# A change to a kernel

A Trainium2 kernel in raw Bass. Each change is traced through the code before it is run; then its result is given, and at the end why.

## The inputs

From the reference program:

~~~python
D_MODEL = 1024
BATCH = 1
SEQ = 256
DEPTH = 2
N_MIXERS = 2
N_RET_LAYERS = (DEPTH + N_MIXERS - 1) // N_MIXERS
N_SB_LAYERS = DEPTH // N_MIXERS
PLE_DIM = 256
D_FF = 2816
FFN_RES_WEIGHT = 0.5
RET_HEADS = 4
RET_DK = D_MODEL // RET_HEADS
RET_QK = RET_HEADS * RET_DK
RET_DV = 2 * RET_DK
RET_V = RET_HEADS * RET_DV
RET_IN = 2 * RET_QK + 2 * RET_V
RET_CHUNK = 128
ROPE_BASE = 10000.0
GN_EPS = 1e-5
SB_HEADS = 8
SB_DH = D_MODEL // SB_HEADS
SB_WIDTH = SB_HEADS * SB_DH
SB_IN = 3 * SB_WIDTH
SB_BLOCK = 128
N_NORMS = 8
RMS_EPS = 1e-6
CONV_WIDTH = D_MODEL
CONV_K = 3
N_HEADS = 16
HEAD_DIM = D_MODEL // N_HEADS
ATTN_WIDTH = N_HEADS * HEAD_DIM
MOBA_BLOCK = 256
MOBA_TOPK = 3
Q_CHUNK = 64
N_CONV_LAYERS = (DEPTH + 1) // 2
N_ATTN_LAYERS = DEPTH // 2
EPS = 1e-6
NEG = -1e30
_drawn_inputs = setup_inputs
def setup_inputs(seed=0):
    out = dict(first_inputs(seed))
    for name, value in second_inputs(seed + 1).items():
        if name != "x":
            out[name + "_2"] = value
    return out
def setup_inputs(seed=0):
    import zlib
    import numpy as np
    out = dict(_drawn_inputs(seed))
    spreads = {}
    factors = {'norm_g_2': 5.584, 'q_norm_g_2': 8.0, 'k_norm_g_2': 8.0}
    for name, (base, spread) in spreads.items():
        noise = np.random.default_rng([zlib.crc32(name.encode()), seed]).standard_normal(out[name].shape)
        drawn = base * np.exp(spread * noise) if base else spread * noise
        out[name] = __import__('jax').numpy.asarray(drawn.astype(out[name].dtype))
    for name, factor in factors.items():
        out[name] = (out[name] * factor).astype(out[name].dtype)
    return out
~~~

## The kernel

This version passes the check below. Parts that the changes do not touch are left out, as marked.

~~~python
from contextlib import ExitStack
import numpy as np
import concourse.bass as bass
from concourse import mybir
F32 = mybir.dt.float32
F32R = mybir.dt.float32r
I32 = mybir.dt.int32
ACT = mybir.ActivationFunctionType
ALU = mybir.AluOpType
AX_X = mybir.AxisListType.X
P = 128
SEQ = 256
NT = SEQ // P
D = 1024
DC = D // P
COLS = 512
# ... lines 17 to 22 stand in the diff
FI = F // FB
FC = F // P
# ... lines 25 to 28 left out
MH, MDH = 16, 64
NEG = -1e30
TWO_PI = 2.0 * np.pi
UPAD = SEQ + 2
# ... lines 33 to 35 left out
RW_QK, RW_QKR, RW_QKT, RW_V, RW_G = 0, 1024, 2048, 3072, 4096
RW_P, RW_Y, RW_GN, RW_DECAY, RW_ROPE = 5120, 5504, 6528, 7040, 7296
# ... lines 38 to 47 stand in the diff
           ("tri", P), ("ones", P), ("dist", 384)]
CONST_AT = {}
# ... lines 50 to 54 left out
def constants():
    c = np.zeros((P, CONST_COLS), np.float32)
    r = np.arange(P)
    def put(name, a):
        lo, hi = CONST_AT[name]
# ... lines 60 to 95 left out
        self.slots = n * per_block if kind == "in" else n
        self.groups = 2 * n if kind == "in" else 4
        self.window = 0 if kind == "in" else (4 if n == 8 else 6)
def make_plan():
    phases, slot, group, used, act, dve = {}, 0, 0, 0, BANKS, BANKS
    release = {}
    for row in phase_list():
        p = Phase(*row)
        p.slot0, p.group0, p.act0, p.dve0 = slot, group, act, dve
# ... lines 105 to 112 left out
        slot += p.slots
        group += p.groups
        act += p.act * p.groups
        dve += p.dve * p.groups
# ... lines 117 to 122 stand in the diff
    return sum(k for _, k in Y_WRITES[:at])
def ret_turned(head, i, y=False):
# ... lines 125 to 139 left out
        at = order.index(q)
# ... lines 141 to 145 left out
def build(nc, x, p_in, positions, norm_gains, ffn_w_gate, ffn_w_up, ffn_w_down, ret_w_in, ret_gn_gain,
          ret_w_out, sb_w_in, sb_w_out, ple_w_gate, ple_w_proj, norm_g_2, conv_w_in_2, conv_w_2,
          conv_w_out_2, attn_w_in_2, q_norm_g_2, k_norm_g_2, attn_w_out_2, consts, out):
    with ExitStack() as ctx:
# ... lines 150 to 157 left out
        x_hi = sb("x_hi", [P, DC, SEQ], F32R)
        x_lo = sb("x_lo", [P, DC, SEQ], F32R)
        y_hi = sb("y_hi", [P, FC, SEQ], F32R)
# ... lines 161 to 163 left out
        post_gain = sb("post_gain", [P, D])
        fg = sb("fg", [P, NT, 2, COLS])
# ... lines 166 to 168 left out
        ident = sb("ident", [P, P])
        gains_a = sb("gains_a", [P, P])
        gains_b = sb("gains_b", [P, 42])
        neg_half = sb("neg_half", [P, 16])
        stat = sb("stat", [P, 136])
        work = sb("work", [P, WORK])
        sums = [ctx.enter_context(nc.psum_tensor(f"sums{i}", [P, COLS], F32)) for i in range(BANKS)]
        turn = [ctx.enter_context(nc.psum_tensor(f"turn{i}", [P, COLS], F32)) for i in range(4)]
# ... lines 177 to 194 left out
        act_read, dve_read = sem("act_read"), sem("dve_read")
# ... lines 196 to 201 left out
        x_hi_made, x_lo_made = sem("x_hi_made"), sem("x_lo_made")
# ... lines 203 to 205 left out
        y_hi_made, y_lo_made = sem("y_hi_made"), sem("y_lo_made")
        p_turned, p_hi_made, p_lo_made = sem("p_turned"), sem("p_hi_made"), sem("p_lo_made")
        gated, gated_sq, fg_made = sem("gated"), sem("gated_sq"), sem("fg_made")
        trig_step, trig_made, angle_made = sem("trig_step"), sem("trig_made"), sem("angle_made")
        out_sent = sem("out_sent")
        mx = {n: sem("mx_" + n) for n in (
            "roped", "rope_step", "turned", "flat", "scores", "weights", "mixed", "stats", "gn_r",
            "gn_step", "gate", "y", "y_step")}
        sbs = {n: sem("sb_" + n) for n in ("turned", "flat", "z", "log", "act_step", "dve_step", "loss", "rem", "a", "o")}
# ... lines 215 to 221 stand in the diff
        pre_gain = {}
        for name, (layer, j) in {"start": (0, 0), "down0": (0, 2), "ret_out": (0, 4), "down1": (0, 6),
                                 "ple_gate0": (1, 0), "down2": (1, 2), "sb_out": (1, 4), "down3": (1, 6)}.items():
            pre_gain[name] = gains_a[:, (layer * 8 + j) * 8:(layer * 8 + j) * 8 + 8]
        pre_gain["ple_gate1"] = gains_b[:, 0:8]
# ... lines 227 to 230 left out
        def lin(value, step, j):
            return value if j is None else j * step + value
        def wait_slot_free(eng, n, j=None):
            if n >= RING:
                kind, value = RELEASE[n - RING]
                if kind == "used":
# ... lines 237 to 242 stand in the diff
                if n >= RAW:
                    sp.wait_ge(lo_made, lin(n - RAW + 1, RING, j))
                for dst, src in parts:
                    sp.dma_start(dst, src).then_inc(raw_loaded[n % RAW], 16)
# ... lines 247 to 286 left out
            def in_weights(name, w, cols, between=None):
                ph = PHASES[name]
                for b, col in enumerate(cols):
                    if b == 2 and between:
                        between()
                    for s in range(ph.per_block):
                        plain(ph.slot0 + b * ph.per_block + s, w, SC * s, col)
# ... lines 294 to 329 left out
            for layer in range(2):
# ... lines 331 to 339 left out
                in_weights(f"ple_proj{layer}", ple_w_proj[layer], [0, COLS])
                out_weights(f"ple_gate{layer}", ple_w_gate[layer], lambda: load_post(f"ple_gate{layer}"))
            in_weights("conv_in", conv_w_in_2[0], [i * D + COLS * half for half in range(2) for i in (1, 2, 0, 3)])
            out_weights("conv_out", conv_w_out_2[0])
            def load_dist():
# ... lines 345 to 351 stand in the diff
                sp.dma_start(out[0, t * P:(t + 1) * P, :], h[:, t, :]).then_inc(out_sent, 16)
            sp.wait_ge(out_sent, 16 * NT)
        @block.tensor
        def _(pe):
            def products(bank, t, n, j, c0, hi, lo, first, last, sign):
                pe.wait_ge(lo_made, lin(n + 1, RING, j))
                rows = slice(t * P, (t + 1) * P)
                for c in range(SC):
# ... lines 360 to 363 left out
                    mm = pe.matmul(bank[:, :], b, wh, start=False, stop=(last and c == SC - 1), skip_group_check=True)
                if sign is not None:
                    mm.then_inc(sign, 1)
            def wait_bank(ph, m, j=None, start=None):
                if j is None:
                    pe.wait_ge(act_read, reads_before(ph, m, True))
                    pe.wait_ge(dve_read, reads_before(ph, m, False))
# ... lines 371 to 381 stand in the diff
                    if hook and s == per - 2:
                        hook()
            def turn_h(b, t):
                for q in range(2):
                    if b == 0:
                        pe.wait_ge(x_loaded, 16 * NT)
                    else:
                        pe.wait_ge(h_new, 4 * (b - 1) + 2 * t + q + 1)
                    for c in range(4):
                        mm = pe.transpose(turn[2 * t + q][:, c * P:(c + 1) * P],
                                          h[:, t, (4 * q + c) * P:(4 * q + c + 1) * P], ident[:, :])
                    mm.then_inc(h_turned, 1)
            def wait_x(b, t):
                pe.wait_ge(x_lo_made, 4 * b + 2 * t + 2)
# ... lines 396 to 404 stand in the diff
                ph = PHASES[name]
                ws = ph.slots - ph.window
# ... lines 407 to 418 left out
                for s in range(ws):
                    for t in range(NT):
                        part(s, t)
                    if s in hooks:
                        hooks[s]()
# ... lines 424 to 432 stand in the diff
                        mm = pe.transpose(turn[0][:, c * SEQ + t * P:c * SEQ + (t + 1) * P],
                                          work[:, 512 + t * FB + c * P:512 + t * FB + (c + 1) * P], ident[:, :])
# ... lines 435 to 444 stand in the diff
                        pe.wait_ge(dve_read, lin(ph.dve0 + 2 * s + 2, 4, j))
                        turn_hidden(s)
                        group(ph, 3 + 2 * s, x_hi, x_lo, j)
                def last_hidden():
                    pe.wait_ge(dve_read, ph.dve0 + 2 * FI)
                    turn_hidden(FI - 1)
                    if f % 2:
                        pe.wait_ge(p_loaded, 32 * (f // 2 + 1))
                        for c in range(2):
                            for t in range(NT):
                                mm = pe.transpose(turn[1][:, c * SEQ + t * P:c * SEQ + (t + 1) * P],
                                                  work[:, 1024 + 256 * t + c * P:1024 + 256 * t + (c + 1) * P], ident[:, :])
                        mm.then_inc(p_turned, 1)
                def rows(count):
                    return lambda: pe.wait_ge(y_lo_made, count)
# ... lines 460 to 468 left out
            def ret_turn_qk(hd):
                pe.wait_ge(mx["roped"], 2 * hd + 2)
                pe.wait_ge(y_lo_made, y_base("ret") + 2 * hd)
                for i in range(2):
                    for c in range(2):
                        for t in range(NT):
                            mm = pe.transpose(turn[i][:, c * SEQ + t * P:c * SEQ + (t + 1) * P],
# ... lines 476 to 478 left out
            def ret_scores(hd):
# ... lines 480 to 484 left out
                for kb in range(2):
                    lo = kb * P
                    for c in range(2):
                        mm = pe.matmul(turn[2][:, kb * SEQ:kb * SEQ + SEQ - lo], k[:, c, lo:lo + P], q[:, c, lo:SEQ],
# ... lines 489 to 498 left out
            def ret_turn_y(hd):
                pe.wait_ge(mx["y"], 2 * hd + 2)
                for i in range(2):
                    for c in range(2):
                        for t in range(NT):
                            mm = pe.transpose(turn[i][:, c * SEQ + t * P:c * SEQ + (t + 1) * P],
# ... lines 505 to 507 left out
            hooks = {}
# ... lines 509 to 530 left out
            def sb_turn(which, half, base):
                pe.wait_ge(act_read, PHASES["sb_in"].act0 + base)
                for i in range(2):
                    for hd in range(2):
                        for t in range(NT):
                            mm = pe.transpose(turn[2 * which + i][:, hd * SEQ + t * P:hd * SEQ + (t + 1) * P],
# ... lines 537 to 539 left out
            def sb_z(hd):
                half, k = hd // 4, hd % 4
                pe.wait_ge(sbs["flat"], 4 * half + 4)
                qT = work[:, SW_QT + k * SEQ:SW_QT + (k + 1) * SEQ]
                kT = work[:, SW_KT + k * SEQ:SW_KT + (k + 1) * SEQ]
# ... lines 545 to 571 left out
            hooks = {
# ... lines 573 to 580 left out
            out_proj("sb_out", 6, y_hi, y_lo,
                     {0: lambda: pe.wait_ge(y_lo_made, yb2 + 4), 4: lambda: pe.wait_ge(y_lo_made, yb2 + 6),
                      6: lambda: pe.wait_ge(y_lo_made, yb2 + 8)},
# ... lines 584 to 586 left out
            def cv_turn(which, half):
                pe.wait_ge(cv["mul"], 4 * half + 2 * which + 2)
                if half:
                    pe.wait_ge(cv["flat"], 2) if which == 0 else pe.wait_ge(cv["y"], 4)
                for i in range(2):
                    for c in range(2):
                        for t in range(NT):
                            at = (CW_C if which == 0 else CW_B) + t * 512 + (2 * i + c) * P
# ... lines 595 to 601 stand in the diff
                      6: lambda: pe.wait_ge(y_lo_made, yb3 + 8)}, {1: lambda: cv_turn(1, 1)})
# ... lines 603 to 608 stand in the diff
                            mm = pe.transpose(turn[2 * which + i][:, c * SEQ + t * P:c * SEQ + (t + 1) * P],
                                              work[:, at + t * 512 + (2 * i + c) * P:at + t * 512 + (2 * i + c + 1) * P],
                                              ident[:, :])
# ... lines 612 to 623 stand in the diff
            def mb_turn_p(hd):
# ... lines 625 to 674 stand in the diff
            pool.wait_ge(const_made, 1)
            step = [0]
            def rsqrt(dst, src, tmp, scale, eps, sign):
                k = src.shape[-1]
                pool.tensor_scalar(tmp, src, scale, eps, ALU.mult, ALU.add).then_inc(pool_step, 1)
                step[0] += 1
                pool.wait_ge(pool_step, step[0])
                pool.tensor_tensor(dst, tmp, neg_half[:, 0:k], ALU.pow).then_inc(sign, 1)
# ... lines 683 to 714 left out
        def _(act):
# ... lines 716 to 726 left out
            def split_to(n):
                while split_next[0] < min(n, SLOTS):
                    split(split_next[0])
                    split_next[0] += 1
            def x_part(b, t):
# ... lines 732 to 735 left out
                act.wait_ge(h_new, 4 * (b - 1) + 2 * t + 2) if b else act.wait_ge(x_loaded, 16 * NT)
                squared(h_squared, 2 * b + t + 1)
                act.activation(junk[:, :], h[:, t, :], ACT.Square, accum_out=h_sq[:, t:t + 1]).then_inc(h_squared, 1)
            def squares(name, t):
                ph = PHASES[name]
                for n in range(2):
                    act.wait_ge(sums_done, ph.group0 + 2 * t + n + 1)
                    squared(act_read, ph.act0 + 2 * t + n + 1)
                    act.activation(junk[:, 0:COLS], sums[(ph.group0 + 2 * t + n) % BANKS][:, :], ACT.Square,
                                   accum_out=f_sq[:, 2 * t + n:2 * t + n + 1]).then_inc(act_read, 1)
            def out_phase(name, b, late, read):
                ph = PHASES[name]
                base, free = ph.slot0, ph.slot0 + ph.slots - ph.window + RING
                split_to(min(base + RING + 1, free))
                for fn in late:
                    fn()
# ... lines 752 to 760 stand in the diff
                act.wait_ge(sums_done, ph.group0 + m + 1)
                kw = dict(scale=r_in[:, m % 2:m % 2 + 1]) if scaled else {}
                act.activation(dst, sums[(ph.group0 + m) % BANKS][:, :], func, **kw).then_inc(act_read, 1)
# ... lines 764 to 767 left out
            def ffn(f, b):
                ph = PHASES[f"ffn_in{f}"]
                def silu(m, j=None):
# ... lines 771 to 774 left out
                    act.activation(work[:, t * FB:(t + 1) * FB], sums[(ph.group0 + m) % BANKS][:, 0:FB], ACT.Silu,
                                   scale=r_in[:, t:t + 1]).then_inc(act_read, 1)
# ... lines 777 to 818 left out
            for hd in range(RH):
                m = 6 * hd
                for t in range(NT):
# ... lines 822 to 825 left out
                    dst = work[:, RW_QK + t * 512:RW_QK + (t + 1) * 512]
# ... lines 827 to 918 left out
            s0 = ph.slot0
# ... lines 920 to 958 left out
            def cv_y_hi(half):
                for c in range(4):
                    act.wait_ge(cv["y"], 4 * half + c + 1)
                    act.activation(y_hi[:, 4 * half + c, :], work[:, CW_Y + c * SEQ:CW_Y + (c + 1) * SEQ],
                                   ACT.Copy).then_inc(y_hi_made, 1)
            for m in range(16):
                half, i, t = m // 8, (m % 8) // 2, m % 2
                if half and t == 0:
# ... lines 967 to 982 stand in the diff
            out_phase("conv_out", 9, [lambda: cv_y_hi(1)], None)
            ph = PHASES["moba_in"]
            b = 9
            start(ph, b)
            for t in range(NT):
                act.wait_ge(r_in_made, 2 * b + t + 1)
# ... lines 989 to 1007 stand in the diff
                    act.activation(sm[:, 0:2], sm[:, 0:2], ACT.Copy, scale=-(MDH ** -0.5)).then_inc(mb["negmax"], 1)
                    act.wait_ge(mb["negmax"], hd + 1)
                    for t in range(NT):
# ... lines 1011 to 1047 stand in the diff
            def split(n, j=None):
                dve.wait_ge(hi_made, lin(n + 1, RING, j))
# ... lines 1050 to 1052 left out
            def split_to(n):
                while split_next[0] < min(n, SLOTS):
                    split(split_next[0])
                    split_next[0] += 1
# ... lines 1057 to 1068 left out
            def gain_rows(name, t):
                ph = PHASES[name]
                dve.wait_ge(post_loaded, 16 * (post_order.index(name) + 1))
                for n in range(2):
                    dve.wait_ge(act_read, ph.act0 + 2 * t + n + 1)
                    dve.tensor_tensor(fg[:, t, n, :], sums[(ph.group0 + 2 * t + n) % BANKS][:, :],
                                      post_gain[:, n * COLS:(n + 1) * COLS], ALU.mult).then_inc(dve_read, 1)
            def add_normed(name, b, t, ready):
                ready()
                dve.wait_ge(r_post_made, 2 * post_order.index(name) + t + 1)
                for q in range(2):
                    dve.scalar_tensor_tensor(out=h[:, t, q * COLS:(q + 1) * COLS], in0=fg[:, t, q, :],
                                             scalar=r_post[:, t:t + 1], in1=h[:, t, q * COLS:(q + 1) * COLS],
                                             op0=ALU.mult, op1=ALU.add).then_inc(h_new, 1)
            def out_phase(name, b, late, first, then):
                ph = PHASES[name]
                base, free = ph.slot0, ph.slot0 + ph.slots - ph.window + RING
                split_to(min(base + RING + 1, free))
                for fn in late:
                    fn()
# ... lines 1089 to 1099 stand in the diff
                out_phase(name, b, late, lambda t: gain_rows(name, t),
                          lambda t: add_normed(name, b, t, lambda: dve.wait_ge(dve_read, ph.dve0 + 2 * t + 2)))
# ... lines 1102 to 1105 left out
            def ffn(f, b):
                ph = PHASES[f"ffn_in{f}"]
                def hidden(m, j=None):
                    t = m % 2
                    dve.wait_ge(act_read, lin(ph.act0 + m + 1, 4, j))
# ... lines 1111 to 1142 left out
            def angles():
                dve.wait_ge(c_loaded, 16 * 4)
                steps = [0]
                def step(ins):
                    steps[0] += 1
                    ins.then_inc(trig_step, 1)
                    dve.wait_ge(trig_step, steps[0])
# ... lines 1150 to 1229 left out
            def y_lo_of(bank, base, k, width=2):
                dve.wait_ge(y_hi_made, base)
                dve.tensor_tensor(y_lo[:, k:k + width, :], bank.rearrange("p (c t) -> p c t", c=width),
                                  y_hi[:, k:k + width, :].bitcast(F32), ALU.subtract).then_inc(y_lo_made, 1)
# ... lines 1234 to 1278 left out
            s0 = ph.slot0
# ... lines 1280 to 1302 left out
            ffn(3, 6)
            ple(1, 7)
# ... lines 1305 to 1346 stand in the diff
                def then(t):
                    for n in range(2):
                        dve.wait_ge(sums_done, ph.group0 + 2 * t + n + 1)
                        cols = slice(n * COLS, (n + 1) * COLS)
# ... lines 1351 to 1357 stand in the diff
            def mb_norm(which, half):
                k = 2 * half + which
                at = (MW_Q, MW_K)[which]
# ... lines 1361 to 1367 stand in the diff
                    mb_steps[0] += 1
                    dve.wait_ge(mb["sq_step"], mb_steps[0])
                    dve.tensor_reduce(qk_sq[:, 8 * t:8 * t + 8], sq.rearrange("p (h d) -> p h d", h=8), AX_X, ALU.add).then_inc(mb["sq"], 1)
                for t in range(NT):
                    rows = work[:, at + t * 512:at + (t + 1) * 512].rearrange("p (h d) -> p h d", h=8)
                    dve.wait_ge(mb["r"], k + 1)
                    dve.tensor_tensor(rows, rows, qk_r[:, 8 * t:8 * t + 8].unsqueeze(2).to_broadcast([P, 8, MDH]),
                                      ALU.mult).then_inc(mb["normed"], 1)
            def mb_finish(hd):
                half = hd // 8
# ... lines 1378 to 1394 stand in the diff
                    dve.wait_ge(mask_loaded, 32)
                    dve.wait_ge(mb["s"], hd + 1)
                    if hd >= 2:
                        dve.wait_ge(mb["pt"], hd - 1)
                    dve.scalar_tensor_tensor(out=work[:, at:at + 384], in0=work[:, MW_DIST:MW_DIST + 384],
                                             scalar=-slope * MDH ** 0.5, in1=turn[hd % 2][:, 0:384],
                                             op0=ALU.mult, op1=ALU.add).then_inc(mb["t"], 1)
# ... lines 1402 to 1434 stand in the diff
INPUTS = ["x", "p", "positions", "norm_gains", "ffn_w_gate", "ffn_w_up", "ffn_w_down", "ret_w_in", "ret_gn_gain",
          "ret_w_out", "sb_w_in", "sb_w_out", "ple_w_gate", "ple_w_proj", "norm_g_2", "conv_w_in_2", "conv_w_2",
          "conv_w_out_2", "attn_w_in_2", "q_norm_g_2", "k_norm_g_2", "attn_w_out_2"]
# ... lines 1438 to 1451 left out
~~~

## The check

Each version is built for the chip and then run in the instruction-level simulator with its race detector on. The run must end, and the outputs must be finite and agree with the reference within bounds. A version can fail by a data race, a semaphore race, a deadlock, NaN or inf, wrong values, a read of memory that it has not written, or a refusal by the build. The simulator fills memory that was never written with NaN and refuses most reads of bytes that still belong to an earlier tile. The race detector takes semaphore waits and drains, with what follows from them, as order. Queue order serves between TensorE's matmuls and transposes, except in the row-tile case below; on another engine it does not order a compute instruction's write after an earlier compute instruction's read, whatever the distance. It also counts as data races, when nothing orders them, two engines on one PSUM bank and 32-partition quadrant, reads included; two matmuls from different row tiles of one tiling mode into one bank and quadrant; and two Pool instructions in which different Q7 cores both read or both write the same 16 partitions, the cores being counted from each operand's start partition. A wait on an engine's compute instruction covers its earlier compute instructions. Most reads of SBUF or PSUM bytes last written under another tensor's name are refused, padding included.

## Change 1, to the kernel above

~~~diff
--- before.py
+++ after.py
@@ -17,6 +17,7 @@
 SC = 2
 RING = 8
 RAW = 4
+TURN_AHEAD = 2
 BANKS = 4
 F = 2816
 FB = 256
@@ -38,10 +39,9 @@
 SW_QK, SW_V, SW_QT, SW_KT, SW_HEAD = 0, 1024, 2048, 3072, 4096
 SW_MASK, SW_NEG, SW_TRI, SW_ONES = 7168, 7552, 7936, 8064
 CW_C, CW_X, CW_B, CW_Z, CW_U = 0, 1024, 2048, 3072, 4096
-CW_TMP = CW_U + 4 * UPAD
-CW_Y = CW_TMP + 512
-MW_Q, MW_V, MW_Z, MW_QT, MW_KT, MW_HEAD = 0, 1024, 2048, 3072, 4096, 5120
-MW_DIST, MW_K, MW_SQ = 6700, 7084, 8108
+CW_Y = CW_U + 4 * UPAD
+MW_Q, MW_K, MW_V, MW_Z, MW_QT, MW_KT = 0, 1024, 2048, 3072, 4096, 5120
+MW_HEAD, MW_DIST, MW_SQ = 6144, 7680, 8064
 AW_FREQ, AW_POS, AW_ANGLE, AW_K, AW_KH = 1536, 1664, 1792, 2048, 2304
 WORK = 8700
 _WIDTHS = [("ident", P), ("inv_freq", P), ("decay", RH * SEQ), ("sb_mask", 384), ("sb_neg", 384),
@@ -117,6 +117,7 @@
         phases[p.name] = p
     return phases, release, slot
 PHASES, RELEASE, SLOTS = make_plan()
+MOBA_BLOCKS = [(0, 0), (1, 0), (0, 1), (1, 1), (2, 0), (2, 1), (3, 0), (3, 1)]
 Y_WRITES = [("ffn0", FI), ("ret", 2 * RH), ("ffn1", FI), ("ffn2", FI), ("sb", SH), ("ffn3", FI), ("conv", DC), ("moba", 4)]
 def y_base(name):
     at = [n for n, _ in Y_WRITES].index(name)
@@ -215,7 +216,7 @@
         cv = {n: sem("cv_" + n) for n in ("mul", "turned", "flat", "step", "y", "pad")}
         mb = {n: sem("mb_" + n) for n in (
             "sq", "sq_step", "r", "normed", "turned", "flat", "s", "t", "max", "negmax", "exp",
-            "pt", "pt_flat", "o", "recip", "y", "y_turned")}
+            "pt", "pt_flat", "o", "recip", "rows", "gated", "y_turned")}
         block = ctx.enter_context(nc.Block())
         boundaries = ["start", "down0", "ret_out", "down1", "ple_gate0", "down2", "sb_out", "down3",
                       "ple_gate1", "conv_out"]
@@ -237,6 +238,16 @@
                     eng.wait_ge(slot_used, lin(value, 6, j))
                 else:
                     eng.wait_ge(sums_done, lin(value, 4, j))
+        def mb_transposed(half):
+            if half == 0:
+                return work[:, MW_QT:MW_QT + 1024], work[:, MW_KT:MW_KT + 1024]
+            rows = fg[:, :, :, :].rearrange("p t q n -> p (t q n)")
+            return rows[:, 0:1024], rows[:, 1024:2048]
+        def mb_values(half):
+            rows = post_gain[:, :] if half else work[:, MW_V:MW_V + 1024]
+            return rows.rearrange("p (t n) -> p t n", t=2)
+        def mb_y_bank(half, i):
+            return turn[0] if (half, i) == (1, 1) else turn[3]
         @block.sync
         def _(sp):
             def load_slot(n, parts, j=None):
@@ -345,7 +356,7 @@
                 sp.wait_ge(cv["y"], DC)
                 sp.dma_start(work[:, MW_DIST:MW_DIST + 384],
                              consts[:, CONST_AT["dist"][0]:CONST_AT["dist"][1]]).then_inc(mask_loaded, 16)
-            in_weights("moba_in", attn_w_in_2[0], [i * D + COLS * half for half in range(2) for i in range(4)], load_dist)
+            in_weights("moba_in", attn_w_in_2[0], [i * D + COLS * half for i, half in MOBA_BLOCKS], load_dist)
             out_weights("moba_out", attn_w_out_2[0])
             for t in range(NT):
                 sp.wait_ge(h_new, 4 * len(boundaries) - 4 + 2 * t + 2)
@@ -371,11 +382,13 @@
                 else:
                     pe.wait_ge(act_read, lin(ph.act0 + ph.act * (m - 3), 4 * ph.act, j))
                     pe.wait_ge(dve_read, lin(ph.dve0 + ph.dve * (m - 3), 4 * ph.dve, j))
-            def group(ph, m, hi, lo, j=None, hook=None):
+            def group(ph, m, hi, lo, j=None, hook=None, new_x=None):
                 wait_bank(ph, m, j)
                 t, per = m % 2, ph.per_block
                 for s in range(per):
                     n = ph.slot0 + (m // 2) * per + s
+                    if new_x is not None:
+                        pe.wait_ge(x_lo_made, 4 * new_x + 2 * t + (2 * s) // per + 1)
                     last = s == per - 1
                     sign = sums_done if last else (slot_used if t == 1 else None)
                     products(sums[(ph.group0 + m) % BANKS], t, n, j, SC * s, hi, lo, s == 0, last, sign)
@@ -396,9 +409,8 @@
             def in_proj(name, b, hooks):
                 ph = PHASES[name]
                 for m in range(ph.groups):
-                    if m < 2:
-                        wait_x(b, m)
-                    group(ph, m, x_hi, x_lo, hook=(lambda: turn_h(b, 1)) if m == 0 else None)
+                    group(ph, m, x_hi, x_lo, hook=(lambda: turn_h(b, 1)) if m == 0 else None,
+                          new_x=b if m < 2 else None)
                     if m in hooks:
                         hooks[m]()
             def out_proj(name, b, hi, lo, waits, hooks):
@@ -424,9 +436,9 @@
                 for s in range(ws, ph.slots):
                     part(s, 0)
                 for s in range(ws, ph.slots):
+                    if s == ph.slots - TURN_AHEAD and b is not None:
+                        turn_h(b, 0)
                     part(s, 1)
-                    if s == ph.slots - 2 and b is not None:
-                        turn_h(b, 0)
             def turn_hidden(i):
                 for c in range(2):
                     for t in range(NT):
@@ -435,10 +447,8 @@
                 mm.then_inc(hid_turned, 1)
             def ffn(f, b):
                 ph = PHASES[f"ffn_in{f}"]
-                wait_x(b, 0)
-                group(ph, 0, x_hi, x_lo, hook=lambda: turn_h(b, 1))
-                wait_x(b, 1)
-                group(ph, 1, x_hi, x_lo)
+                group(ph, 0, x_hi, x_lo, hook=lambda: turn_h(b, 1), new_x=b)
+                group(ph, 1, x_hi, x_lo, new_x=b)
                 with pe.Fori(0, (FI - 1) // 2) as j:
                     for s in range(2):
                         group(ph, 2 + 2 * s, x_hi, x_lo, j)
@@ -595,7 +605,7 @@
                             mm = pe.transpose(turn[2 * which + i][:, c * SEQ + t * P:c * SEQ + (t + 1) * P],
                                               work[:, at:at + P], ident[:, :])
                     mm.then_inc(cv["turned"], 1)
-            in_proj("conv_in", 8, {4: lambda: cv_turn(0, 0), 8: lambda: cv_turn(1, 0), 12: lambda: cv_turn(0, 1)})
+            in_proj("conv_in", 8, {5: lambda: cv_turn(0, 0), 9: lambda: cv_turn(1, 0), 13: lambda: cv_turn(0, 1)})
             yb3 = y_base("conv")
             out_proj("conv_out", 9, y_hi, y_lo,
                      {0: lambda: pe.wait_ge(y_lo_made, yb3 + 4), 4: lambda: pe.wait_ge(y_lo_made, yb3 + 6),
@@ -603,6 +613,8 @@
             def mb_turn(which, half):
                 at = (MW_Q, MW_K)[which]
                 pe.wait_ge(mb["normed"], 4 * half + 2 * which + 2)
+                if half:
+                    pe.wait_ge(mb["flat"], 2 * which + 2)
                 for i in range(2):
                     for c in range(2):
                         for t in range(NT):
@@ -612,12 +624,13 @@
                     mm.then_inc(mb["turned"], 1)
             def mb_scores(hd):
                 half, k = hd // 8, hd % 8
-                pe.wait_ge(mb["flat"], 4 * half + 4)
-                if k >= 2:
+                pe.wait_ge(mb["flat"], 8 if half else 6)
+                if hd >= 2:
                     pe.wait_ge(mb["t"], hd - 1)
                 c, r = k // 2, slice((k % 2) * MDH, (k % 2 + 1) * MDH)
-                qT = work[r, MW_QT + c * SEQ:MW_QT + (c + 1) * SEQ]
-                kT = work[r, MW_KT + c * SEQ:MW_KT + (c + 1) * SEQ]
+                q, k_t = mb_transposed(half)
+                qT = q[r, c * SEQ:(c + 1) * SEQ]
+                kT = k_t[r, c * SEQ:(c + 1) * SEQ]
                 b = turn[hd % 2]
                 pe.matmul(b[:, 0:P], qT[:, 0:P], kT[:, 0:P], start=True, stop=True, skip_group_check=True)
                 pe.matmul(b[:, P:384], qT[:, P:SEQ], kT[:, 0:SEQ], start=False, stop=True, skip_group_check=True).then_inc(mb["s"], 1)
@@ -625,50 +638,55 @@
                 pe.wait_ge(mb["exp"], 2 * hd + 2)
                 if hd:
                     pe.wait_ge(mb["pt_flat"], hd)
+                else:
+                    pe.wait_ge(mb["flat"], 8)
                 at = MW_HEAD + (hd % 2) * 768
                 for c in range(3):
                     mm = pe.transpose(turn[2][:, c * P:(c + 1) * P], work[:, at + c * P:at + (c + 1) * P], ident[:, :])
                 mm.then_inc(mb["pt"], 1)
             def mb_mix(hd):
+                half = hd // 8
                 pe.wait_ge(mb["pt_flat"], hd + 1)
-                if hd % 8:
-                    pe.wait_ge(mb["y"], 2 * hd)
+                pe.wait_ge(act_read, PHASES["moba_in"].act0 + 10 + 2 * half)
                 at = MW_HEAD + (hd % 2) * 768 + 384
-                v = work[:, MW_V:MW_V + 1024].rearrange("p (t n) -> p t n", t=2)
+                v = mb_values(half)
                 cols = slice((hd % 8) * MDH, (hd % 8 + 1) * MDH)
-                b = turn[3]
+                b = turn[hd % 2][:, 384:512]
                 pe.matmul(b[:, 0:MDH], work[:, at:at + P], v[:, 0, cols], start=True, stop=True, skip_group_check=True)
                 pe.matmul(b[:, MDH:2 * MDH], work[:, at + P:at + 2 * P], v[:, 0, cols], start=False, stop=False, skip_group_check=True)
                 pe.matmul(b[:, MDH:2 * MDH], work[:, at + 2 * P:at + 3 * P], v[:, 1, cols], start=False, stop=True,
                           skip_group_check=True).then_inc(mb["o"], 1)
-            def mb_stage(half, k):
+            def mb_stage(k):
                 for i, fn in ((0, mb_scores), (2, mb_mix), (1, mb_turn_p)):
-                    if 0 <= k - i < 4:
+                    if 0 <= k - i < MH // 2:
                         for hd in range(2):
-                            fn(8 * half + 2 * (k - i) + hd)
-            def mb_turn_y(half):
-                pe.wait_ge(mb["y"], 16 * half + 16)
-                for i in range(2):
-                    for c in range(2):
-                        for t in range(NT):
-                            mm = pe.transpose(turn[i][:, c * SEQ + t * P:c * SEQ + (t + 1) * P],
-                                              work[:, MW_Z + t * 512 + (2 * i + c) * P:MW_Z + t * 512 + (2 * i + c + 1) * P],
-                                              ident[:, :])
-                    mm.then_inc(mb["y_turned"], 1)
+                            if fn is mb_mix and k - i >= MH // 2 - 2:
+                                pe.wait_ge(mb["rows"], 2 * (2 * (k - i) + hd) - 2)
+                            fn(2 * (k - i) + hd)
+            def mb_turn_y(half, i):
+                pe.wait_ge(mb["gated"], 2 * half + 2)
+                bank = mb_y_bank(half, i)
+                if (half, i) == (0, 0):
+                    pe.wait_ge(mb["flat"], 8)
+                elif (half, i) != (1, 1):
+                    pe.wait_ge(y_lo_made, y_base("moba") + 2 * half + i)
+                at = (MW_Q, MW_K)[half]
+                for c in range(2):
+                    for t in range(NT):
+                        mm = pe.transpose(bank[:, c * SEQ + t * P:c * SEQ + (t + 1) * P],
+                                          work[:, at + t * 512 + (2 * i + c) * P:at + t * 512 + (2 * i + c + 1) * P],
+                                          ident[:, :])
+                mm.then_inc(mb["y_turned"], 1)
             yb4 = y_base("moba")
-            hooks = {2: lambda: mb_turn(0, 0), 4: lambda: mb_turn(1, 0), 12: lambda: mb_turn_after(0), 13: lambda: mb_turn_after(1)}
-            hooks.update({5 + k: lambda k=k: mb_stage(0, k) for k in range(6)})
-            hooks[11] = lambda: mb_turn_y(0)
-            hooks.update({14 + k: lambda k=k: mb_stage(1, k) for k in range(2)})
-            def mb_turn_after(which):
-                pe.wait_ge(y_lo_made, yb4 + 2)
-                mb_turn(which, 1)
+            hooks = {3: lambda: mb_turn(0, 0), 5: lambda: mb_turn(1, 0), 7: lambda: mb_turn(0, 1),
+                     8: lambda: (mb_turn(1, 1), mb_stage(0)),
+                     14: lambda: (mb_stage(6), mb_turn_y(0, 0)), 15: lambda: (mb_stage(7), mb_turn_y(0, 1))}
+            hooks.update({8 + k: lambda k=k: mb_stage(k) for k in range(1, 6)})
             in_proj("moba_in", 9, hooks)
-            out_hooks = {k: lambda k=k: mb_stage(1, k + 2) for k in range(3)}
-            out_hooks[3] = lambda: (mb_stage(1, 5), mb_turn_y(1))
             out_proj("moba_out", None, y_hi, y_lo,
-                     {0: lambda: pe.wait_ge(y_lo_made, yb4 + 2), 4: lambda: pe.wait_ge(y_lo_made, yb4 + 3),
-                      6: lambda: pe.wait_ge(y_lo_made, yb4 + 4)}, out_hooks)
+                     {0: lambda: pe.wait_ge(y_lo_made, yb4 + 1), 2: lambda: pe.wait_ge(y_lo_made, yb4 + 2),
+                      4: lambda: pe.wait_ge(y_lo_made, yb4 + 3), 6: lambda: pe.wait_ge(y_lo_made, yb4 + 4)},
+                     {0: lambda: mb_stage(8), 1: lambda: mb_stage(9), 3: lambda: (mb_turn_y(1, 0), mb_turn_y(1, 1))})
         @block.gpsimd
         def _(pool):
             pool.memset(neg_half[:, :], -0.5).then_inc(const_made, 1)
@@ -752,9 +770,9 @@
                 split_to(free)
                 if read:
                     read(0)
+                split_to(base + ph.slots + 4)
                 if b is not None:
                     x_part(b, 0)
-                split_to(base + ph.slots + 4)
                 if read:
                     read(1)
             def copy_rows(ph, m, dst, func=ACT.Copy, sign=None, scaled=True):
@@ -967,16 +985,16 @@
                     act.wait_ge(cv["turned"], 2 if i < 2 else 4)
                 at = (CW_C, CW_X, CW_B, CW_Z)[i] + t * 512
                 copy_rows(ph, m, work[:, at:at + 512], ACT.Silu if i == 3 else ACT.Copy)
-                if m in (4, 12):
+                if m in (5, 13):
                     for k in range(2):
                         act.wait_ge(cv["turned"], 4 * half + k + 1)
                         if half:
-                            act.wait_ge(cv["y"], 4)
+                            act.wait_ge(cv["step"], 12)
                         else:
                             act.wait_ge(cv["pad"], 1)
                         act.activation(work[:, CW_U:CW_U + 4 * UPAD].rearrange("p (c t) -> p c t", c=4)[:, 2 * k:2 * k + 2, 2:UPAD],
                                        turn[k][:, :].rearrange("p (c t) -> p c t", c=2), ACT.Copy).then_inc(cv["flat"], 1)
-                if m == 9:
+                if m == 10:
                     cv_y_hi(0)
                 if m % 2 == 1:
                     split_to(min(ph.slot0 + 4 * (m // 2) + 12, ph.slot0 + 36))
@@ -989,19 +1007,16 @@
             def mb_flat(which, half):
                 for i in range(2):
                     act.wait_ge(mb["turned"], 4 * half + 2 * which + i + 1)
-                    if half:
-                        act.wait_ge(mb["s"], 8)
-                    at = (MW_QT if which == 0 else MW_KT) + 512 * i
-                    act.activation(work[:, at:at + 512], turn[2 * which + i][:, :], ACT.Copy,
+                    act.activation(mb_transposed(half)[which][:, 512 * i:512 * (i + 1)], turn[2 * which + i][:, :], ACT.Copy,
                                    scale=gains_b[:, 40 + which:41 + which]).then_inc(mb["flat"], 1)
-            def mb_stage(half, k):
-                for hd in range(8 * half + 2 * k - 2, 8 * half + 2 * k) if 1 <= k < 5 else ():
+            def mb_stage(k):
+                for hd in range(2 * k - 2, 2 * k) if 1 <= k < MH // 2 + 1 else ():
                     at = MW_HEAD + (hd % 2) * 768
                     act.wait_ge(mb["pt"], hd + 1)
                     if hd >= 2:
                         act.wait_ge(mb["o"], hd - 1)
                     act.activation(work[:, at + 384:at + 768], turn[2][:, 0:384], ACT.Copy).then_inc(mb["pt_flat"], 1)
-                for hd in range(8 * half + 2 * k, 8 * half + 2 * k + 2) if k < 4 else ():
+                for hd in range(2 * k, 2 * k + 2) if k < MH // 2 else ():
                     sm = soft[:, 6 * (hd % 8):6 * (hd % 8) + 6]
                     at = MW_HEAD + (hd % 2) * 768
                     act.wait_ge(mb["max"], 2 * hd + 2)
@@ -1011,37 +1026,39 @@
                         cols = slice(at, at + P) if t == 0 else slice(at + P, at + 384)
                         act.activation(work[:, cols], work[:, cols], ACT.Exp, scale=MDH ** -0.5, bias=sm[:, t:t + 1],
                                        accum_out=sm[:, 2 + t:3 + t]).then_inc(mb["exp"], 1)
-            def mb_y_hi(half):
-                for i in range(2):
-                    act.wait_ge(mb["y_turned"], 2 * half + i + 1)
-                    act.activation(y_hi[:, 4 * half + 2 * i:4 * half + 2 * i + 2, :],
-                                   turn[i][:, :].rearrange("p (c t) -> p c t", c=2), ACT.Copy).then_inc(y_hi_made, 1)
+            def mb_y_hi(half, i):
+                act.wait_ge(mb["y_turned"], 2 * half + i + 1)
+                act.activation(y_hi[:, 4 * half + 2 * i:4 * half + 2 * i + 2, :],
+                               mb_y_bank(half, i)[:, :].rearrange("p (c t) -> p c t", c=2), ACT.Copy).then_inc(y_hi_made, 1)
             for m in range(16):
-                half, i, t = m // 8, (m % 8) // 2, m % 2
-                if i < 2 and half:
-                    act.wait_ge(mb["turned"], 2 * i + 2)
-                if i == 2 and half:
-                    act.wait_ge(mb["o"], 8)
-                if i == 3 and half:
-                    act.wait_ge(mb["y_turned"], 2)
-                at = (MW_Q, MW_K, MW_V, MW_Z)[i] + t * 512
-                copy_rows(ph, m, work[:, at:at + 512], ACT.Silu if i == 3 else ACT.Copy)
-                if m in (2, 4):
-                    mb_flat(m // 2 - 1, 0)
-                if m % 2 == 1:
-                    split_to(min(ph.slot0 + 4 * (m // 2) + 12, ph.slot0 + 36))
-                if 5 <= m < 11:
-                    mb_stage(0, m - 5)
-                if m == 11:
-                    mb_y_hi(0)
-                if m in (12, 13):
-                    mb_flat(m - 12, 1)
+                (i, half), t = MOBA_BLOCKS[m // 2], m % 2
+                if i < 2:
+                    if half:
+                        act.wait_ge(mb["turned"], 2 * i + 2)
+                    dst = work[:, (MW_Q, MW_K)[i] + t * 512:(MW_Q, MW_K)[i] + (t + 1) * 512]
+                elif i == 2:
+                    dst = mb_values(half)[:, t, :]
+                else:
+                    if half:
+                        act.wait_ge(mb["gated"], t + 1)
+                    dst = work[:, MW_Z + t * 512:MW_Z + (t + 1) * 512]
+                copy_rows(ph, m, dst, ACT.Silu if i == 3 else ACT.Copy)
+                if m in (1, 3, 5):
+                    split_to(ph.slot0 + 2 * m + 10)
+                if m in (3, 5, 7, 8):
+                    mb_flat(*{3: (0, 0), 5: (1, 0), 7: (0, 1), 8: (1, 1)}[m])
+                if m == 7:
+                    split_to(ph.slot0 + 22)
+                if m >= 8:
+                    mb_stage(m - 8)
+                    split_to(ph.slot0 + 24 + 2 * (m - 8))
                 if m >= 14:
-                    mb_stage(1, m - 14)
-            split_to(PHASES["moba_out"].slot0 + 8)
-            for k in range(2, 6):
-                mb_stage(1, k)
-            mb_y_hi(1)
+                    mb_y_hi(0, m - 14)
+            split_to(SLOTS)
+            mb_stage(8)
+            mb_stage(9)
+            mb_y_hi(1, 0)
+            mb_y_hi(1, 1)
         @block.vector
         def _(dve):
             split_next = [0]
@@ -1089,11 +1106,11 @@
                 split_to(free)
                 first(0)
                 then(0)
+                split_to(base + ph.slots + 4)
                 if b is not None:
                     x_part(b, 0)
-                split_to(base + ph.slots + 4)
                 first(1)
-                split_to(base + ph.slots + 6)
+                split_to(base + ph.slots + 5)
                 then(1)
             def plain_post(name, b, late):
                 ph = PHASES[name]
@@ -1305,42 +1322,45 @@
             ph = PHASES["conv_in"]
             dve.memset(work[:, CW_U:CW_U + 4 * UPAD].rearrange("p (c t) -> p c t", c=4)[:, :, 0:2], 0.0).then_inc(cv["pad"], 1)
             start(ph, 8)
-            conv_steps = [0]
             def cv_mul(half, which, t):
                 a, b = ((CW_C, CW_X), (CW_B, CW_Z))[which]
                 dve.wait_ge(act_read, ph.act0 + 8 * half + 4 * which + 2 + t + 1)
                 dve.tensor_tensor(work[:, a + t * 512:a + (t + 1) * 512], work[:, a + t * 512:a + (t + 1) * 512],
                                   work[:, b + t * 512:b + (t + 1) * 512], ALU.mult).then_inc(cv["mul"], 1)
             def cv_conv(half):
+                for k in range(3):
+                    for c in range(4):
+                        u = work[:, CW_U + c * UPAD + k:CW_U + c * UPAD + k + SEQ]
+                        y = work[:, CW_Y + c * SEQ:CW_Y + (c + 1) * SEQ]
+                        tap = gains_b[:, 16 + 8 * k + 4 * half + c:17 + 8 * k + 4 * half + c]
+                        if k == 0:
+                            dve.wait_ge(cv["flat"], 2 * half + c // 2 + 1)
+                            if half:
+                                dve.wait_ge(y_lo_made, y_base("conv") + 4)
+                            dve.tensor_scalar(y, u, tap, None, ALU.mult).then_inc(cv["step"], 1)
+                        else:
+                            dve.wait_ge(cv["step"], 12 * half + 4 * (k - 1) + c + 1)
+                            dve.scalar_tensor_tensor(out=y, in0=u, scalar=tap, in1=y, op0=ALU.mult,
+                                                     op1=ALU.add).then_inc(cv["step"], 1)
+            def cv_gate(half):
                 for c in range(4):
-                    u = work[:, CW_U + c * UPAD:CW_U + (c + 1) * UPAD]
-                    tmp = [work[:, CW_TMP + k * SEQ:CW_TMP + (k + 1) * SEQ] for k in range(2)]
-                    tap = [gains_b[:, 16 + 8 * k + 4 * half + c:17 + 8 * k + 4 * half + c] for k in range(3)]
-                    def step(ins):
-                        conv_steps[0] += 1
-                        ins.then_inc(cv["step"], 1)
-                        dve.wait_ge(cv["step"], conv_steps[0])
-                    dve.wait_ge(cv["flat"], 2 * half + c // 2 + 1)
-                    if half or c:
-                        dve.wait_ge(cv["y"], 4 * half + c)
-                    step(dve.tensor_scalar(tmp[0], u[:, 0:SEQ], tap[0], None, ALU.mult))
-                    for k in (1, 2):
-                        step(dve.scalar_tensor_tensor(out=tmp[k % 2], in0=u[:, k:k + SEQ], scalar=tap[k], in1=tmp[(k + 1) % 2],
-                                                      op0=ALU.mult, op1=ALU.add))
+                    y = work[:, CW_Y + c * SEQ:CW_Y + (c + 1) * SEQ]
+                    dve.wait_ge(cv["step"], 12 * half + 8 + c + 1)
                     dve.wait_ge(cv["turned"], 4 * half + 2 + c // 2 + 1)
-                    dve.tensor_tensor(work[:, CW_Y + c * SEQ:CW_Y + (c + 1) * SEQ], tmp[0],
-                                      turn[2 + c // 2][:, (c % 2) * SEQ:(c % 2 + 1) * SEQ], ALU.mult).then_inc(cv["y"], 1)
+                    dve.tensor_tensor(y, y, turn[2 + c // 2][:, (c % 2) * SEQ:(c % 2 + 1) * SEQ], ALU.mult).then_inc(cv["y"], 1)
                 for c in range(4):
                     y_lo_of(work[:, CW_Y + c * SEQ:CW_Y + (c + 1) * SEQ], y_base("conv") + 4 * half + c + 1, 4 * half + c, 1)
-            split_to(ph.slot0 + 16)
+            split_to(ph.slot0 + 14)
             cv_mul(0, 0, 0); cv_mul(0, 0, 1)
             split_to(ph.slot0 + 20)
+            cv_conv(0)
             cv_mul(0, 1, 0); cv_mul(0, 1, 1)
             split_to(ph.slot0 + 24)
-            cv_conv(0)
-            split_to(ph.slot0 + 28)
+            cv_gate(0)
+            split_to(ph.slot0 + 30)
             cv_mul(1, 0, 0); cv_mul(1, 0, 1)
             split_to(ph.slot0 + 36)
+            cv_conv(1)
             cv_mul(1, 1, 0); cv_mul(1, 1, 1)
             def add_sums(name):
                 ph = PHASES[name]
@@ -1351,7 +1371,7 @@
                         dve.tensor_tensor(h[:, t, cols], sums[(ph.group0 + 2 * t + n) % BANKS][:, :], h[:, t, cols],
                                           ALU.add).then_inc(h_new, 1)
                 return then
-            out_phase("conv_out", 9, [lambda: cv_conv(1)], lambda t: None, add_sums("conv_out"))
+            out_phase("conv_out", 9, [lambda: cv_gate(1)], lambda t: None, add_sums("conv_out"))
             ph = PHASES["moba_in"]
             start(ph, 9)
             mb_steps = [0]
@@ -1361,7 +1381,7 @@
                 for t in range(NT):
                     rows = work[:, at + t * 512:at + (t + 1) * 512]
                     sq = work[:, MW_SQ:MW_SQ + 512]
-                    dve.wait_ge(act_read, ph.act0 + 8 * half + 2 * which + t + 1)
+                    dve.wait_ge(act_read, ph.act0 + 4 * half + 2 * which + t + 1)
                     if 2 * k + t:
                         dve.wait_ge(mb["sq"], 2 * k + t)
                     dve.tensor_tensor(sq, rows, rows, ALU.mult).then_inc(mb["sq_step"], 1)
@@ -1378,17 +1398,23 @@
                 sm = soft[:, 6 * (hd % 8):6 * (hd % 8) + 6]
                 dve.wait_ge(mb["exp"], 2 * hd + 2)
                 dve.reciprocal(sm[:, 4:6], sm[:, 2:4]).then_inc(mb["recip"], 1)
+                dve.wait_ge(mb["turned"], 6 + 2 * half)
                 dve.wait_ge(mb["recip"], hd + 1)
                 dve.wait_ge(mb["o"], hd + 1)
                 for t in range(NT):
-                    dve.wait_ge(act_read, ph.act0 + 8 * half + 6 + t + 1)
-                    z = work[:, MW_Z + t * 512 + (hd % 8) * MDH:MW_Z + t * 512 + (hd % 8 + 1) * MDH]
-                    dve.scalar_tensor_tensor(out=z, in0=turn[3][:, t * MDH:(t + 1) * MDH], scalar=sm[:, 4 + t:5 + t],
-                                             in1=z, op0=ALU.mult, op1=ALU.mult).then_inc(mb["y"], 1)
-            def mb_stage(half, k):
-                for hd in range(8 * half + 2 * k - 4, 8 * half + 2 * k - 2) if 2 <= k < 6 else ():
+                    at = (MW_Q, MW_K)[half] + t * 512 + (hd % 8) * MDH
+                    dve.tensor_scalar(work[:, at:at + MDH], turn[hd % 2][:, 384 + t * MDH:384 + (t + 1) * MDH],
+                                      sm[:, 4 + t:5 + t], None, ALU.mult).then_inc(mb["rows"], 1)
+            def mb_gate(half):
+                dve.wait_ge(mb["rows"], 16 * half + 16)
+                for t in range(NT):
+                    y = work[:, (MW_Q, MW_K)[half] + t * 512:(MW_Q, MW_K)[half] + (t + 1) * 512]
+                    dve.wait_ge(act_read, ph.act0 + 12 + 2 * half + t + 1)
+                    dve.tensor_tensor(y, y, work[:, MW_Z + t * 512:MW_Z + (t + 1) * 512], ALU.mult).then_inc(mb["gated"], 1)
+            def mb_stage(k):
+                for hd in range(2 * k - 4, 2 * k - 2) if k >= 2 else ():
                     mb_finish(hd)
-                for hd in range(8 * half + 2 * k, 8 * half + 2 * k + 2) if k < 4 else ():
+                for hd in range(2 * k, 2 * k + 2) if k < MH // 2 else ():
                     sm = soft[:, 6 * (hd % 8):6 * (hd % 8) + 6]
                     at = MW_HEAD + (hd % 2) * 768
                     slope = float(np.float32(2.0 ** (-8.0 * (hd + 1) / MH)))
@@ -1402,33 +1428,30 @@
                     dve.wait_ge(mb["t"], hd + 1)
                     dve.tensor_reduce(sm[:, 0:1], work[:, at:at + P], AX_X, ALU.max).then_inc(mb["max"], 1)
                     dve.tensor_reduce(sm[:, 1:2], work[:, at + P:at + 384], AX_X, ALU.max).then_inc(mb["max"], 1)
-            def mb_y_lo(half):
-                for i in range(2):
-                    y_lo_of(turn[i][:, :], y_base("moba") + 2 * half + i + 1, 4 * half + 2 * i)
+            def mb_y_lo(half, i):
+                y_lo_of(mb_y_bank(half, i)[:, :], y_base("moba") + 2 * half + i + 1, 4 * half + 2 * i)
             s0 = ph.slot0
             split_to(s0 + 12)
             mb_norm(0, 0)
             split_to(s0 + 16)
             mb_norm(1, 0)
             split_to(s0 + 20)
-            mb_stage(0, 0)
-            mb_stage(0, 1)
-            split_to(s0 + 24)
-            mb_stage(0, 2)
-            mb_stage(0, 3)
-            split_to(s0 + 28)
-            mb_stage(0, 4)
-            mb_stage(0, 5)
             mb_norm(0, 1)
-            mb_y_lo(0)
             mb_norm(1, 1)
-            split_to(s0 + 36)
-            mb_stage(1, 0)
-            mb_stage(1, 1)
-            split_to(PHASES["moba_out"].slot0 + 8)
-            for k in range(2, 6):
-                mb_stage(1, k)
-            mb_y_lo(1)
+            split_to(s0 + 22)
+            for k in range(8):
+                mb_stage(k)
+                if k == 5:
+                    mb_gate(0)
+                split_to(s0 + 24 + 2 * k)
+                if k >= 6:
+                    mb_y_lo(0, k - 6)
+            split_to(SLOTS)
+            mb_stage(8)
+            mb_stage(9)
+            mb_gate(1)
+            mb_y_lo(1, 0)
+            mb_y_lo(1, 1)
             then = add_sums("moba_out")
             then(0)
             then(1)
~~~

### Trace

1. Diff order, what each hunk touches.
 - Constants: TURN_AHEAD=2. CW_TMP goes, so CW_Y=4096+4·258=5128. The MW map is redrawn: Q 0, K 1024, V 2048, Z 3072, QT 4096, KT 5120, HEAD 6144, DIST 7680, SQ 8064.
 - MOBA_BLOCKS gives the new block order. mb_y splits into mb_rows and mb_gated.
 - Helpers place half 1 of QT/KT in `fg`, V half 1 in `post_gain`, and the y turns in turn[3] or turn[0].
 - `group` takes per-slot x_lo_made waits. out_proj turns h one part earlier.
 - Conv: hook and reader indices move by one; taps accumulate in place in CW_Y; cv_gate is split off.
 - MoBA on PE, ACT and DVE: sixteen heads in one pipeline of stages 0..9. The mix output moves from turn[3] to `turn[hd % 2][:, 384:512]`.
 - out_phase: splits come before x_part.

2. Space. HEAD 6144+1536=7680, DIST ends at 8064, SQ ends at 8576, under WORK=8700. CW_Y ends at 6152 and overlaps KT and the first 8 columns of HEAD. ACT's flats into KT follow "turned", which follows "normed" on DVE, issued after the y_lo reads, and ACT's own y_hi reads complete before those. The load of DIST starts at 7680, clear of conv data.

3. `new_x`. With per=4, the waits are 4b+2t+1 for s=0,1 and 4b+2t+2 for s=2,3. Slots 0,1 use chunks 0..3, which is half q=0. The counts fit, and the t=1 turn hook at s=2 still comes before group 1.

4. h turn. At s=slots-2, `turn_h(b, 0)` waits on h_new. DVE makes it from t=0 sums, all issued before this loop, after `split_to(free)`, where free covers at least all slots of the phase (RING 8 against window 4 or 6). DVE and ACT then split only later slots. No cycle forms.

5. Conv. Steps are 12 per half. Tap k of chunk c waits 12·half+4(k-1)+c+1, the previous tap on that chunk. Half 1 overwrites CW_Y after y_lo_made base+4; those subtractions waited on y_hi_made, so ACT's reads are done too. U half 1 is rewritten after `cv["step"]`≥12, all reads of half 0. Gate waits step 12·half+8+c+1, the last tap. cv_turn(0,1) at hook 13 still waits flat≥2.

6. Half-1 storage. V half 1 is written by groups 10,11; mb_mix waits act0+12, correct. V half 0 is groups 8,9, act0+10. QT/KT half 1 fill `fg` 0..2047, exactly NT·2·512. Flats count (0,0)=2, (1,0)=4, (0,1)=6, (1,1)=8. scores(0) waits 6, which frees turn[0],turn[1]; turn_p(0) waits 8, which frees turn[2]. Rows of half 0 go to MW_Q after turned≥6, half 1 to MW_K after turned≥8: both closed.

7. Gate. gate(0) at DVE stage 5 waits rows≥16 (heads 0..7 finish by stage 5) and act0+14, group 13. Group 13 precedes PE stage 5, so it is reachable. Z half 1 is copied after gated. turn_y(0,0) uses turn[3] after flat≥8. (0,1) waits y_lo_made base+1, (1,0) waits base+2. (1,1) uses turn[0] after gated≥4, hence rows≥32.

8. Bank sharing in a middle stage. Does a mix write bank turn[0] while DVE reads scores there? PE stage 4: scores(8,9), mix(4,5), turn_p(6,7). DVE stage 4: finish(4) waits o≥5, finish(5) waits o≥6, then t(8) reads turn[0]; both mixes are finished. PE stage 5 begins with scores(10), `pe.wait_ge(mb["t"], hd - 1)` =9, so t(8) is finished before anything of stage 5 touches turn[0]; scores(11) waits 10 for turn[1]. That wait protects the mixes of stage 5 as well.

9. First stages. Stages 0 and 1 have no mix; stage 2 mixes 0,1 after scores(4),(5), whose waits t≥3 and t≥4 cover t(2), t(3). Closed by those counts.

10. Tail stages 8 and 9 have no scores, since `0 <= k - i < MH // 2` fails at k=8, i=0. The replacement is `pe.wait_ge(mb["rows"], 2 * (2 * (k - i) + hd) - 2)`. Stage 8: head 12 waits rows≥22, head 13 waits 24. Stage 9: head 14 waits 26, head 15 waits 28. finish(hd) brings rows to 2hd+2, so 22 means finish(10) and 24 means finish(11).
 DVE stage 7 runs finish(10), finish(11), then t(14) reading `turn[hd % 2][:, 0:384]`=turn[0], then t(15) reading turn[1]. Neither 22 nor 24 reaches t(14) or t(15). For stage 9, 26 means finish(12), issued after t(15), so that one holds.

11. Could another wait order t(14) before mix(12)? Candidates in PE order after scores(15):
 - mix(10), mix(11): o signals only, pt_flat 11 and 12.
 - turn_p(12),(13): exp up to 28, made in ACT stage 6 from max of head 13, DVE stage 6.
 - turn_y(0,1): y_lo_made base+1, from `mb_y_lo(0, k - 6)` at k=6, before DVE stage 7; gated 2, older.
 - moba_out s=0: lo_made s0+33. moba_in has 8·4=32 slots; DVE `split_to(s0 + 24 + 2 * k)` reaches 34 at k=5. Wait key 0 is y_lo_made base+1. Key 2, base+2, would follow t(15), but stage 8 is hook 0, before s=2.
 - sums banks: act_read of moba_in groups; group 15 is copied before ACT stage 7.
 - mix(12): `mb["pt_flat"]`≥13, ACT stage 7's first copy, which waits pt≥13 and o≥11, not max or t of head 14.
 Nothing carries t(14). Part of the out_proj body is left out, but its printed wait table names no later event for s=0.

12. Consequence. mix(12) writes turn[0] columns 384..511 on all quadrants while DVE t(14) may read columns 0..383 of that bank. The Trainium skill's PSUM page states that collisions go by bank and quadrant, disjoint columns included. The same holds for mix(13) and t(15) in turn[1]. No value depends on it, as the columns are disjoint; the start flag clears bits only.

13. Deadlock in the tail: finish(12) waits o≥13, mix(12) waits rows≥22 and pt_flat≥13, both produced earlier. t(14) waits s≥15 and pt≥13, both given in PE stage 7. No cycle.

14. Weighing: layout, counts and operands close. The one open place is stage 8, where the rows wait covers the earlier mix output of the bank but not its last score read. The forecast is a data race, a PSUM bank conflict between TensorE and VectorE, with doubt left for the hidden out_proj lines.

Verdict before the run: it fails with a data race (chance of passing: 20 in 100).

### Result

The version failed with a data race.

~~~text
PsumBankConflict: PSUM bank conflict (core 0): PE WRITE(turn0) and the earlier DVE READ(turn0) both use PSUM bank 4, partitions 0-31, and nothing orders them: the earlier instruction is DVE instruction #1036 and engine PE is only synchronized with DVE instructions through #1032.
Prior Instruction I-11735 : DVE TensorScalarPtr wait:S[mb_pt]>=13 out=[dt.float32@work_set+6144:[[8700, 128], [1, 384]]] in=[dt.float32@work_set+7680:[[8700, 128], [1, 384]], -0.04419417306780815, dt.float32@turn0_set:[[512, 128], [1, 384]]] op0=AluOpType.mult reverse0=False op1=AluOpType.add reverse1=False apply_transpose=False is_tensor_scalar_addr=False is_scalar_tensor_tensor=True is_tensor_tensor_scan=False negate_second_output=False  update:S[mb_t]++1
Current Instruction I-7246 :  PE Matmult wait:S[act_read]>=196 out=[dt.float32@turn0_set+384:[[512, 128], [1, 64]]] in=[dt.float32@post_gain_set+256:[[1024, 128], [1, 64]], dt.float32@work_set+6528:[[8700, 128], [1, 128]]] start_tensor_calc=True stop_tensor_calc=True tile_size=(128, 128) tile_position=(0, 0) 
~~~

## Trying a fix

Steps 10 to 12 found it. DVE #1036 is t(14), reading turn0; the PE matmul into turn0+384 is mix(12), and #1032 ends finish(10), which is rows≥22. The repair must supply t≥15 before mix(12) and t≥16 before mix(13).

~~~diff
--- before.py
+++ after.py
@@ -663,4 +663,5 @@
                             if fn is mb_mix and k - i >= MH // 2 - 2:
                                 pe.wait_ge(mb["rows"], 2 * (2 * (k - i) + hd) - 2)
+                                pe.wait_ge(mb["t"], min(2 * (k - i) + hd + 3, MH))
                             fn(2 * (k - i) + hd)
             def mb_turn_y(half, i):
~~~

The added counts are 15, 16, 16, 16 for mixes 12 to 15, so both last score reads precede stage 8; the rows waits still cover stage 9. DVE needs only s≥16, pt≥14 and o≥12 for t(15), all from PE stage 7, so no cycle forms. Increment 16 of t follows increment 15 through DVE's own wait. What remains is a second fault in the tail or in hidden out_proj lines. Chance of passing: 87 in 100.

The patched version passed the check.

The run confirms the cure: `mb_mix(12)` now waits for the score read of head 14 and `mb_mix(13)` for that of head 15. The counts of 16 in stage 9 add no order, since the rows waits there already cover both reads. The words "both last score reads precede stage 8" are false: `mb_mix(12)`, the first step of stage 8, waits for 15 only, so the read of head 15 in `turn[1]` may still run beside it. That is harmless, because `mb_mix(12)` writes `turn[0]`, another bank. The same wait could stand in `mb_mix`. In "DVE needs only s≥16, pt≥14 and o≥12", the "only" is false: `mb_finish(11)` also waits `mb["exp"]` for 24. The check ran in the simulator; the patched version was not run on a chip.

## Why change 1 failed

The deciding rule is the Trainium skill's PSUM rule: two engines on one bank and quadrant need order, whatever the columns. Before the change, mixes used `turn[3]`, apart from the score banks. Through stage 7, the wait in `mb_scores` protected the shared bank. On a chip an overlap raises `PSUM_COLLISION` and can corrupt the read; no chip run was made.

The trace in hindsight. The forecast was right, and steps 10 and 11 decided it. One sentence of step 12 is false for a chip: "No value depends on it, as the columns are disjoint". The Trainium skill's PSUM page states that a colliding read mostly returns wrong data even when the columns are disjoint, so the scores of head 14 can be damaged. The forecast does not rest on that sentence.

Step 11 rested partly on the left-out body of `out_proj`; the result settles that doubt for the wait that was missing. The twin pair in step 12, `mb_mix(13)` against the head 15 read in `turn[1]`, was never reported by itself; the patched version orders it with a wait for 16. It passed with all the lines behind steps 2 to 7 and 13 unchanged, so the check found no second fault behind the first.

To carry over. When an output moves into free columns of a PSUM bank that another engine still reads, check that waits order every write against each access of the other engine to the same bank and quadrant, whatever its columns, above all in the tail stages of a pipeline, where the step that used to carry that wait no longer runs.
